# A change to a kernel

A Trainium2 kernel in raw Bass. Each change is traced through the code before it is run; then its result is given, and at the end why.

## The inputs

From the reference program:

~~~python
D_MODEL = 1024
BATCH = 1
SEQ = 1024
DEPTH = 2
GROUP_W = D_MODEL // 4
SSM_HEADS = 4
SSM_HEAD_DIM = GROUP_W // SSM_HEADS
SSM_GROUPS = 2
SSM_STATE = 128
SSM_CONV = 4
SSM_CHUNK = 128
SSM_XBC = GROUP_W + 2 * SSM_GROUPS * SSM_STATE
MLA_HEADS = 4
MLA_NOPE = 64
MLA_ROPE = 32
MLA_V = GROUP_W // MLA_HEADS
MLA_Q_RANK = 256
MLA_KV_RANK = 128
RET_HEADS = 4
RET_DK = 64
RET_DV = GROUP_W // RET_HEADS
RET_CHUNK = 128
NSA_HEADS = 4
NSA_DK = 64
NSA_DV = GROUP_W // NSA_HEADS
NSA_CMP_LEN = 32
NSA_CMP_STRIDE = 16
NSA_CMP_HID = 256
NSA_SLC_LEN = 64
NSA_TOPN = 16
NSA_WIN = 512
D_FF = 4 * D_MODEL
Q_BLOCK = 128
ROPE_THETA = 10000.0
EPS = 1e-5
NEG_INF = -1e30
FORCED_SCORE = 1e9
DEEPNORM_ALPHA = (2.0 * DEPTH) ** 0.25
DEEPNORM_BETA = (8.0 * DEPTH) ** -0.25
D_IN = sum(IN_SPLITS)
kernel_name = 'hybrid_ssd_mla_retention_nsa'
~~~

The reference program's inputs, by name, type and shape:

~~~text
x: float32 [1, 1024, 1024]
ln_emb_g: float32 [1024]
ln_emb_b: float32 [1024]
w_in: float32 [2, 1024, 3120]
conv_w: float32 [2, 4, 768]
conv_b: float32 [2, 768]
dt_bias: float32 [2, 4]
a_log: float32 [2, 4]
d_skip: float32 [2, 4]
ssm_norm_g: float32 [2, 256]
q_norm_g: float32 [2, 256]
w_uq: float32 [2, 256, 384]
kv_norm_g: float32 [2, 128]
w_ukv: float32 [2, 128, 512]
cmp_pe_k: float32 [2, 32, 64]
cmp_w1_k: float32 [2, 2048, 256]
cmp_w2_k: float32 [2, 256, 64]
cmp_pe_v: float32 [2, 32, 64]
cmp_w1_v: float32 [2, 2048, 256]
cmp_w2_v: float32 [2, 256, 64]
w_out: float32 [2, 1024, 1024]
ln1_g: float32 [2, 1024]
ln1_b: float32 [2, 1024]
w_mlp1: float32 [2, 1024, 4096]
w_mlp2: float32 [2, 4096, 1024]
ln2_g: float32 [2, 1024]
ln2_b: float32 [2, 1024]
~~~

## The kernel

This version passes the check below. Parts that the changes do not touch are left out, as marked.

~~~python
from collections import namedtuple
from contextlib import ExitStack, contextmanager
import numpy as np
import concourse.bass as bass
from concourse import mybir
F32 = mybir.dt.float32
F32R = mybir.dt.float32r
ACT = mybir.ActivationFunctionType
ALU = mybir.AluOpType
AX = mybir.AxisListType
P = 128
D = 1024
T = 1024
DEPTH = 2
NT = T // P
KT = D // P
GW = D // 4
# ... lines 18 to 22 left out
QR, KVR, ROPE, NOPE = 256, 128, 32, 64
QD = NOPE + ROPE
# ... lines 25 to 32 left out
SPLITS = dict(z=GW, xbc=XBC, dt=H, cq=QR, ckv=KVR, kr=ROPE, rq=GW, rk=GW, rv=GW, rg=GW,
              nq=GW, kc=HD, vc=HD, ks=HD, vs=HD, kw=HD, vw=HD, gate=3 * H)
COL = dict(zip(SPLITS, np.cumsum([0] + list(SPLITS.values()))[:-1].tolist()))
D_IN = sum(SPLITS.values())
# ... lines 37 to 39 left out
def shape_tables():
# ... lines 41 to 65 left out
    return {
# ... lines 67 to 70 left out
        "t_rope_mla": np.ascontiguousarray(rope(ROPE).transpose(1, 0, 2)),
# ... lines 72 to 84 left out
def phase(nc, *names):
    first = min(nc.free_semaphores)
    sems = [nc.alloc_semaphore(n, num=first + i) for i, n in enumerate(names)]
    yield namedtuple("Semaphores", names)(*sems)
    nums = [s.num for s in sems]
    assert max(nums) - min(nums) == len(nums) - 1
    nc.all_engine_barrier(sems_to_clear=range(min(nums), max(nums) + 1))
    for s in sems:
        nc.release_semaphore(s)
def ordered(eng, sem):
    done = [0]
    def step(instruction):
        done[0] += 1
        instruction.then_inc(sem, 1)
        eng.wait_ge(sem, done[0])
    return step
def tokens(ap, c0, c1):
    return ap.rearrange("(t p) c -> p t c", p=P)[:, :, c0:c1]
def weight_slot(w, c0, n):
    return w.rearrange("(k p) c -> p k c", p=P)[:, :, bass.ds(c0, n)]
def level(nc, c, name):
    gap = (HALVES_AT - nc.sbuf_base) % 1024
    if gap:
        c.enter_context(nc.sbuf_tensor(f"{name}_room", [P, gap // 4], F32))
class Norm(namedtuple("Norm", "stats mv var rstd shift power gain bias")):
    pass
def norm_tiles(nc, c, tag):
    sb = lambda n, shape: c.enter_context(nc.sbuf_tensor(f"{tag}_{n}", shape, F32))
    return Norm(sb("stats", [P, NT, 2, 6]), sb("mv", [P, NT, 2]), sb("var", [P, NT]), sb("rstd", [P, NT]),
                sb("shift", [P, NT]), sb("power", [P, 1]), sb("gain", [P, D]), sb("bias", [P, D]))
def embed(nc, x, gain, bias, h, residual, hi, lo, ahead, ident, next_w):
    with ExitStack() as c:
        n = norm_tiles(nc, c, "emb")
        tr = c.enter_context(nc.psum_tensor("emb_tr", [P, 8, 512], F32))
        s = c.enter_context(phase(nc, *(f"x_loaded{t}" for t in range(NT)), "gains_loaded", "power_set", "stats_ready", "moments_ready",
# ... lines 120 to 122 left out
        with nc.Block() as block:
            @block.sync
            def _(sp):
                for t in range(NT):
                    sp.dma_start(h[:, t, :], x[t * P:(t + 1) * P, :]).then_inc(x_loaded[t], 16)
                    if t == 1:
                        sp.dma_start(n.gain[:], gain.partition_broadcast(P)).then_inc(s.gains_loaded, 16)
                        sp.dma_start(n.bias[:], bias.partition_broadcast(P)).then_inc(s.gains_loaded, 16)
                load_first_columns(sp, ahead, next_w)
# ... lines 132 to 136 left out
            def _(dve):
# ... lines 138 to 145 left out
                def finish(t):
                    dve.wait_ge(s.centred, t + 1)
                    dve.wait_ge(s.gains_loaded, 32)
# ... lines 149 to 176 left out
            def _(pool):
                pool.memset(n.power[:], -0.5).then_inc(s.power_set, 1)
                pool.wait_ge(s.power_set, 1)
# ... lines 180 to 207 left out
            def _(pe):
                for t in range(NT):
                    pe.wait_ge(s.normed, t + 1)
                    for half in range(2):
# ... lines 212 to 214 left out
                        for j in range(4):
                            k = 4 * half + j
                            mm = pe.transpose(tr[:, g % 8, j * P:(j + 1) * P], h[:, t, k * P:(k + 1) * P], ident[:])
                        mm.then_inc(s.turned, 1)
class Ahead:
    def __init__(self, tile, sem):
        self.tile, self.sem, self.count = tile, sem, 0
    def load(self, sp, dst, src):
        sp.dma_start(dst, src).then_inc(self.sem, 16)
        self.count += 16
def load_first_columns(sp, ahead, w):
    raw = ahead.tile[:].rearrange("p (k c) -> p k c", k=KT)
    for c0, n, at in projection_groups()[0].parts:
        ahead.load(sp, raw[:, :, at:at + n], weight_slot(w["w_in"], c0, n))
# ... lines 229 to 234 stand in the diff
    w_out, w1, w2 = w["w_out"], w["w_mlp1"], w["w_mlp2"]
    last = out_rows is not None
    store_to = out_rows if last else residual
    with ExitStack() as c:
        n1 = norm_tiles(nc, c, f"norm{l}")
        tr = c.enter_context(nc.psum_tensor(f"dense{l}_tr", [P, 4, 512], F32))
        acc = c.enter_context(nc.psum_tensor(f"dense{l}_acc", [P, 4, 512], F32))
        s = c.enter_context(phase(nc, "gains_loaded", "wo_loaded0", "wo_loaded1", "wo_loaded2", "wo_loaded3", "wo_hi", "wo_lo", "y_turned", "y_hi", "y_lo", "out_ready",
                                  "h_added", "power_set", "stats_ready", "moments_ready", "var_ready", "rstd_ready",
                                  "shift_ready", "centred", "scaled", "normed", "h_turned", "h_hi", "h_lo",
                                  "w1_loaded", "w2_loaded", "w1_hi", "w1_lo", "w2_hi", "w2_lo", "hid_ready", "relu_ready",
                                  "square_ready", "a_hi", "a_lo", "down_ready", "down_added", "alpha_scaled", "h_loaded0", "h_loaded1", "h_stored"))
        h_loaded = [s.h_loaded0, s.h_loaded1]
        wo_loaded = [s.wo_loaded0, s.wo_loaded1, s.wo_loaded2, s.wo_loaded3]
        raw1 = ahead.tile[:, 0:KT * FF].rearrange("p (k f) -> p k f", k=KT)
        level(nc, c, f"mlp{l}")
        w1hi, w1lo = (c.enter_context(nc.sbuf_tensor(f"mlp{l}_{n}", [P, KT, FF], F32R)) for n in ("w1hi", "w1lo"))
# ... lines 252 to 293 left out
        def gain(dve, m):
            t = m % NT
            dve.wait_ge(s.gains_loaded, 32 * (m // NT) + 32)
# ... lines 297 to 326 left out
        def turn_h(pe, m):
# ... lines 328 to 333 left out
            for half in range(2):
# ... lines 335 to 337 left out
                for j in range(4):
                    k = 4 * half + j
                    mm = pe.transpose(tr[:, turn_bank(m, half), j * P:(j + 1) * P], h[:, t, k * P:(k + 1) * P], ident[:])
                mm.then_inc(s.h_turned, 1)
        with ExitStack() as c1:
            sb1 = lambda n, shape, dt=F32R: c1.enter_context(nc.sbuf_tensor(f"out{l}_{n}", shape, dt))
            wo_raw = sb1("raw", [P, 2, D], F32)
            wo_hi, wo_lo = sb1("whi", [P, KT, D]), sb1("wlo", [P, KT, D])
            wo_ahead = ahead.tile[:, 0:2 * D].rearrange("p (k d) -> p k d", k=2)
            raw_of = lambda k: (wo_raw if k // 2 % 2 else wo_ahead)[:, k % 2, :]
            here = lambda t: slice(t * P, (t + 1) * P)
            with nc.Block() as block:
                @block.sync
                def _(sp):
# ... lines 352 to 366 left out
                    sp.dma_start(n1.gain[:], w["ln1_g"].partition_broadcast(P)).then_inc(s.gains_loaded, 16)
                    sp.dma_start(n1.bias[:], w["ln1_b"].partition_broadcast(P)).then_inc(s.gains_loaded, 16)
# ... lines 369 to 378 left out
                def _(pool):
                    pool.memset(n1.power[:], -0.5).then_inc(s.power_set, 1)
                    pool.wait_ge(s.power_set, 1)
# ... lines 382 to 384 left out
                def _(pe):
                    def turn_y(t):
                        for half in range(2):
# ... lines 388 to 390 left out
                            for j in range(4):
                                k = 4 * half + j
                                mm = pe.transpose(tr[:, bank, j * P:(j + 1) * P], h[:, t, k * P:(k + 1) * P], ident[:])
# ... lines 394 to 425 left out
                def _(act):
# ... lines 427 to 432 left out
                    for k in range(KT):
                        if k < 2:
                            act.wait_ge(ahead.sem, ahead.count)
# ... lines 436 to 497 left out
        with ExitStack() as c1:
            sb1 = lambda n, shape, dt=F32R: c1.enter_context(nc.sbuf_tensor(f"mlp{l}_{n}", shape, dt))
            raw2 = sb1("raw2", [P, 2, D], F32)
            w2hi, w2lo = ([sb1(f"{n}{i}", [P, 2, D]) for i in range(2)] for n in ("w2hi", "w2lo"))
            ahi = [sb1(f"ahi{i}", [P, 2, T]) for i in range(2)]
            alo = [sb1(f"alo{i}", [P, 2, T]) for i in range(2)]
            square = sb1("square", [P, 2, 512], F32)
# ... lines 505 to 508 left out
            with nc.Block() as block:
                @block.sync
                def _(sp):
# ... lines 512 to 515 left out
                    for g in range(G):
# ... lines 517 to 519 left out
                        if g == 0:
                            sp.wait_ge(s.normed, NT)
                            sp.dma_start(n1.gain[:], w["ln2_g"].partition_broadcast(P)).then_inc(s.gains_loaded, 16)
                            sp.dma_start(n1.bias[:], w["ln2_b"].partition_broadcast(P)).then_inc(s.gains_loaded, 16)
                    if next_w is not None:
                        sp.wait_ge(s.w1_lo, 2 * G)
                        load_first_columns(sp, ahead, next_w)
# ... lines 527 to 736 left out
def projection_groups():
    groups = [Group(GW + H, [(COL["z"], GW, 0), (COL["dt"], H, GW)])]
    groups += [Group(2 * P, [(COL["xbc"] + 2 * P * i, 2 * P, 0)]) for i in range(XBC // (2 * P))]
    groups += [Group(GW, [(COL["rq"] + GW * i, GW, 0)]) for i in range(4)]
    half = (COL["rq"] - COL["cq"]) // 2
    groups += [Group(half, [(COL["cq"] + half * i, half, 0)]) for i in range(2)]
    groups += [Group(GW, [(COL["nq"], GW, 0)]), Group(GW, [(COL["kc"], P, 0), (COL["ks"], HD, P), (COL["kw"], HD, P + HD)])]
    groups += [Group(TOK, [(COL["vs"], HD, 0), (COL["vw"], HD, HD), (COL["gate"], 3 * H, 2 * HD)])]
    assert sum(g.width for g in groups) == D_IN
    return groups
def mixers(nc, l, proj, proj_T, tok, tab, w, ahead, ident, hi, lo, y):
# ... lines 748 to 750 left out
    GN = len(groups)
    GROUP_W = groups[0].width
    assert max(g.width for g in groups) == GROUP_W
    assert max(g.width for g in groups[GR:]) <= GW
    UX, UT = NT, NT + 2 * NC
    SLOTS = UT + NT * (GN - GR)
    GF = GN - 3
    by_features = lambda g: GF <= g < GN - 1
    SF, ST = UT + NT * (GF - GR), UT + NT * (GN - 1 - GR)
    unit_of = lambda slot: slot if slot < SF else SF + (slot - SF) // 2 if slot < ST else slot - NT
    S0, SSTEP, R0, RSTEP = UT + 1, 4, UT + 4 * NT + 1, 5
    last_unit = [NT - 1] + [UX + 4 * i + 3 for i in range(3)] + [unit_of(UT + NT * i + NT - 1) for i in range(GN - GR)]
    loaded_to = lambda g: 16 * sum(len(groups[i].parts) for i in range(g % 2 or 2, g + 1, 2))
    tag = f"mix{l}"
    with ExitStack() as c:
# ... lines 766 to 771 stand in the diff
        rows_of = lambda flat, g: flat[:, 0:KT * (GW if g else GROUP_W)].rearrange("p (k c) -> p k c", k=KT)
        whi = [rows_of((whi0, whi1)[g % 2], g) for g in range(GN)]
        wlo = [rows_of((wlo0, wlo1)[g % 2], g) for g in range(GN)]
        y_ssd, z, y_ret, stage = (y[:, :, GW * i:GW * (i + 1)] for i in range(4))
        dtr = sb("dtr", [P, NT, H])
        early = -(-nc.sbuf_base // 32) * 32
        sb("early", [P, 12 * GW + 16])
        xT = nc.alloc_sbuf_tensor_at(f"{tag}_xT", [P, 2, T + CONV - 1], F32, offset=early)
        th = nc.alloc_sbuf_tensor_at(f"{tag}_th", [P, T], F32, offset=early + 8 * (T + CONV))
        qkvg = nc.alloc_sbuf_tensor_at(f"{tag}_qkvg", [P, 3, 4 * GW], F32, offset=early)
        power, ones = sb("power", [P, H]), sb("ones", [P, P])
        upto, later, mask = sb("upto", [P, P]), sb("later", [P, P]), sb("mask", [P, H, P])
        cw, cb = sb("cw", [P, NC, CONV]), sb("cb", [P, NC])
# ... lines 785 to 792 left out
        junk, ss, rr = sb("junk", [P, GW]), sb("ss", [P, NT]), sb("rr", [P, NT])
# ... lines 794 to 799 left out
        acc = [c.enter_context(nc.psum_tensor(f"{tag}_acc{i}", [P, 512], F32)) for i in range(3)]
        newp, trp, rowsp, cbp, yp = (c.enter_context(nc.psum_tensor(f"{tag}_{n}", [P, 512], F32))
                                     for n in ("newp", "trp", "rowsp", "cbp", "yp"))
        s = c.enter_context(phase(nc, "loaded0", "loaded1", "whi_ready", "wlo_ready", "unit_done", "taken", "stored0", "stored1",
# ... lines 804 to 809 left out
                                  "squared", "meaned", "rooted", "normed",
# ... lines 811 to 814 left out
        loaded, stored = [s.loaded0, s.loaded1], [s.stored0, s.stored1]
        row_loaded = [s.row_loaded0, s.row_loaded1, s.row_loaded2]
        heads = lambda ap: ap.rearrange("p (h d) -> p h d", d=HD)
        per = lambda ap, n=HD: ap.unsqueeze(2).to_broadcast([P, H, n])
        bc = lambda ap: ap.unsqueeze(1).to_broadcast([P, NT, H])
# ... lines 820 to 822 left out
        with nc.Block() as block:
            @block.sync
            def _(sp):
                def load(g):
                    sp.wait_ge(s.wlo_ready, g)
                    for c0, n, at in groups[g].parts:
                        sp.dma_start(raw[:, :, at:at + n], weight_slot(w["w_in"], c0, n)).then_inc(loaded[g % 2], 16)
                def store(g, half):
# ... lines 831 to 837 left out
                    to = tok if g == GN - 1 else proj[:, groups[g].parts[0][0]:groups[g].parts[0][0] + n]
                    sp.dma_start(to[half * 512:(half + 1) * 512, :].rearrange("(t p) c -> p t c", p=P), here[:, :, 0:n]).then_inc(stored[half], 16)
                def load_row(t):
# ... lines 841 to 846 left out
                    sp.dma_start(qkvg[:, t % 3, :], proj[t * P:(t + 1) * P, COL["rq"]:COL["rq"] + 4 * GW]).then_inc(row_loaded[t % 3], 16)
                with nc.allow_non_contiguous_dma(reason="a few KB of conv weights, turned"):
# ... lines 849 to 852 left out
                    sp.dma_start(dst[:], src.partition_broadcast(P)).then_inc(s.consts, 16)
                for dst, name in ((upto, "t_upto"), (later, "t_later"), (mask, "t_ret_mask"), (rope, "t_rope_ret"),
                                  (kfac, "t_ret_k"), (xi, "t_ret_xi"), (chunk, "t_ret_chunk")):
                    sp.dma_start(dst[:], tab[name]).then_inc(s.tables, 16)
                for g in range(1, GR + 1):
                    load(g)
                for unit in range(UT, SLOTS):
                    g, t = GR + (unit - UT) // NT, (unit - UT) % NT
                    if t == 1 and g + 1 < GN:
                        load(g + 1)
                    if t == 3 or t == 7:
                        store(g, t // 4)
# ... lines 865 to 870 stand in the diff
            def _(pool):
                pool.memset(power[:], -0.5).then_inc(s.zeroed, 1)
                pool.memset(xT[:, 0, 0:CONV - 1], 0.0).then_inc(s.zeroed, 1)
                pool.memset(xT[:, 1, 0:CONV - 1], 0.0).then_inc(s.zeroed, 1)
                pool.memset(ones[:], 1.0).then_inc(s.zeroed, 1)
                pool.memset(rstate[:], 0.0).then_inc(s.zeroed, 1)
                pool.wait_ge(s.zeroed, 5)
                def low(g):
                    n = groups[g].width
                    pool.wait_ge(s.whi_ready, g + 1)
                    pool.tensor_tensor(wlo[g][:, :, 0:n], raw[:, :, 0:n], whi[g][:, :, 0:n].bitcast(F32),
                                       ALU.subtract).then_inc(s.wlo_ready, 1)
                for g in range(1, GR + 1):
                    low(g)
                for unit in range(UT, R0 + RSTEP * (NT + 1)):
                    if unit < SLOTS and (unit - UT) % NT == 2 and GR + 1 + (unit - UT) // NT < GN:
                        low(GR + 1 + (unit - UT) // NT)
                    t, j = chunk_at(unit - SSTEP, S0, SSTEP)
                    if j == 2:
                        pool.wait_ge(s.meaned, t + 1)
                        pool.tensor_tensor(rr[:, t:t + 1], ss[:, t:t + 1], power[:, 0:1], ALU.pow).then_inc(s.rooted, 1)
# ... lines 892 to 896 left out
            def _(pe):
# ... lines 898 to 901 left out
                def tokens_unit(unit, g, t):
                    n, b = groups[g].width, g
                    pe.wait_ge(s.wlo_ready, g + 1)
# ... lines 905 to 911 left out
                def projected_features(slot, g, j):
                    unit, cols, half, part = unit_of(slot), slice(j // 4 * P, (j // 4 + 1) * P), j // 2 % 2, j % 2
                    if part == 0:
                        pe.wait_ge(s.wlo_ready, g + 1)
# ... lines 916 to 925 left out
                def features_unit(unit, ch, half):
                    g = GX + ch // 2
                    b, cols = g, slice((ch % 2) * P, (ch % 2 + 1) * P)
                    pe.wait_ge(s.wlo_ready, g + 1)
# ... lines 930 to 944 left out
                def state_space(t, j):
                    here = slice(t * P, (t + 1) * P)
                    if j == 0:
# ... lines 948 to 950 left out
                        for ch in range(4):
                            mm = pe.transpose(trp[:, ch * P:(ch + 1) * P], xc[:, ch, here], ident[:])
# ... lines 953 to 988 left out
                def retention(t, j):
                    v = qkvg[:, t % 3, 2 * GW:3 * GW]
                    if j == 0:
# ... lines 992 to 997 left out
                        for n in range(4):
                            mm = pe.transpose(trp[:, n * P:(n + 1) * P], qk[:, t % 2, 2 * n:2 * n + 2, :], ident[:])
                        mm.then_inc(s.qk_turned, 1)
                    elif j == 1:
# ... lines 1002 to 1007 left out
                        for h in range(H):
                            rows = slice(HD * (h % 2), HD * (h % 2 + 1))
                            mm = pe.matmul((rowsp, cbp)[h % 2][:, (h // 2) * P:(h // 2 + 1) * P], qkT[rows, t % 2, 2 + h // 2, :], qkT[rows, t % 2, h // 2, :],
# ... lines 1011 to 1049 left out
                        else:
                            tokens_unit(unit_of(unit), g, t)
                    t, j = chunk_at(unit, S0, SSTEP)
                    if j is not None:
                        state_space(t, j)
                    t, j = chunk_at(unit, R0, RSTEP)
                    if j is not None:
                        retention(t, j)
            @block.scalar
            def _(act):
                def split_hi(g):
                    n = groups[g].width
# ... lines 1062 to 1068 stand in the diff
                def take_z(t):
                    act.wait_ge(s.unit_done, t + 1)
                    act.activation(z[:, t, :], acc[t % 3][:, 0:GW], ACT.Copy)
                    act.activation(dtr[:, t, :], acc[t % 3][:, GW:GW + H], ACT.Copy).then_inc(s.taken, 1)
                def take_x(ch, half):
                    unit = UX + 2 * ch + half
                    act.wait_ge(s.unit_done, unit + 1)
                    if ch >= 2:
                        act.wait_ge(s.silu_done, ch - 1)
                    cols = slice(half * 512, (half + 1) * 512)
                    act.activation(xT[:, ch % 2, CONV - 1 + half * 512:CONV - 1 + (half + 1) * 512], acc[unit % 3][:], ACT.Copy)
                    act.activation(conv[:, ch % 2, cols], acc[unit % 3][:], ACT.Identity, bias=cb[:, ch:ch + 1],
# ... lines 1081 to 1112 left out
                def square(t):
                    act.wait_ge(s.y_gated, t + 1)
                    act.activation(junk[:], y_ssd[:, t, :], ACT.Square, accum_out=ss[:, t:t + 1]).then_inc(s.squared, 1)
# ... lines 1116 to 1129 left out
                def ret_square(t):
# ... lines 1131 to 1133 left out
                    act.activation(off[:], heads(y_ret[:, t, :]), ACT.Square).then_inc(s.ret_squared, 1)
# ... lines 1135 to 1157 left out
                for unit in range(UT, R0 + RSTEP * (NT + 1)):
                    if unit < SLOTS:
                        take(unit)
                        if (unit - UT) % NT == 1 and GR + 1 + (unit - UT) // NT < GN:
# ... lines 1162 to 1177 left out
            def _(dve):
                def low_first():
                    n = groups[0].width
                    dve.wait_ge(s.whi_ready, 1)
                    dve.tensor_tensor(wlo[0][:, :, 0:n], raw[:, :, 0:n], whi[0][:, :, 0:n].bitcast(F32),
                                      ALU.subtract).then_inc(s.wlo_ready, 1)
# ... lines 1184 to 1229 left out
                def state_space(t, j):
                    b = t % 2
                    xh = heads(xb[:, b, 0:GW])
                    if j == 0:
# ... lines 1234 to 1236 left out
                        dve.tensor_tensor(E[:], rowsp[:].rearrange("p (h l) -> p h l", h=H), per(acs[:, t, :], P),
                                          ALU.subtract).then_inc(s.e_set, 1)
                        dve.wait_ge(s.e_set, t + 1)
                        dve.tensor_tensor(E[:], E[:], later[:].unsqueeze(1).to_broadcast([P, H, P]),
                                          ALU.add).then_inc(s.e_masked, 1)
                    elif j == 1:
# ... lines 1243 to 1246 left out
                        dve.tensor_tensor(xdt[:, b, :, :], xh, per(dt[:, t, :]), ALU.mult).then_inc(s.xdt_ready, 1)
                        dve.tensor_tensor(heads(y_ssd[:, t, :]), xh, per(skip[:]), ALU.mult).then_inc(s.skipped, 1)
                        dve.wait_ge(s.xdt_ready, t + 1)
                        dve.wait_ge(s.dend_ready, 1)
                        dve.tensor_tensor(xdd[:, b, :, :], xdt[:, b, :, :], per(dend[:, t, :]), ALU.mult).then_inc(s.xdd_ready, 1)
                    elif j == 2:
# ... lines 1253 to 1256 left out
                        dve.tensor_tensor(m[:].rearrange("p (g r) l -> p g r l", g=2), E[:].rearrange("p (g r) l -> p g r l", g=2),
                                          cbp[:, 0:2 * P].rearrange("p (g l) -> p g l", g=2).unsqueeze(2).to_broadcast([P, 2, 2, P]),
                                          ALU.mult).then_inc(s.m_ready, 1)
                    else:
# ... lines 1261 to 1265 left out
                        if t:
                            dve.wait_ge(s.exps_ready, 1)
                            dve.wait_ge(s.state_ready, t)
                            dve.tensor_tensor(state[:], state[:], per(etot[:, t, :]), ALU.mult).then_inc(s.state_decayed, 1)
# ... lines 1270 to 1273 left out
                def state_space_out(t):
# ... lines 1275 to 1277 left out
                    if t:
                        dve.wait_ge(s.y_out, t)
                        dve.tensor_tensor(off[:], heads(yp[:, GW:2 * GW]), per(eacs[:, t, :]), ALU.mult).then_inc(s.y_scaled, 1)
# ... lines 1281 to 1291 left out
                def state_space_mean(t):
                    dve.wait_ge(s.squared, t + 1)
                    dve.tensor_scalar(ss[:, t:t + 1], ss[:, t:t + 1], 1.0 / GW, EPS, ALU.mult, ALU.add).then_inc(s.meaned, 1)
                def state_space_norm(t):
                    dve.wait_ge(s.rooted, t + 1)
                    dve.scalar_tensor_tensor(y_ssd[:, t, :], y_ssd[:, t, :], rr[:, t:t + 1], gain[:], ALU.mult, ALU.mult).then_inc(s.normed, 1)
                def rotate(t):
                    q_in = heads(qkvg[:, t % 3, 0:2 * GW])
                    x1, x2 = q_in[:, :, 0:HD // 2], q_in[:, :, HD // 2:HD]
                    cos = rope[:, t, 0:HD // 2].unsqueeze(1).to_broadcast([P, 2 * H, HD // 2])
                    sin = rope[:, t, HD // 2:HD].unsqueeze(1).to_broadcast([P, 2 * H, HD // 2])
# ... lines 1303 to 1319 left out
                    dve.tensor_tensor(k_here, k_here, per(kfac[:]), ALU.mult).then_inc(s.k_scaled, 1)
                def retention(t, j):
# ... lines 1322 to 1330 left out
                    elif j == 2:
                        if t < NT - 1:
# ... lines 1333 to 1336 left out
                            for half in range(2):
                                rows = slice(HD * half, HD * (half + 1))
                                for n in range(2):
                                    here = rstate[rows, n, HD * half:HD * (half + 1)]
                                    new = newp[rows, n * P + HD * half:n * P + HD * (half + 1)]
                                    i = dve.scalar_tensor_tensor(here, here, chunk[rows, n:n + 1], new, ALU.mult, ALU.add)
# ... lines 1343 to 1349 left out
                    elif j == 4:
                        dve.wait_ge(s.ret_ready, t + 1)
                        dve.tensor_tensor(heads(y_ret[:, t, :]), heads(yp[:, 0:GW]), per(xi[:]), ALU.mult).then_inc(s.ret_out, 1)
# ... lines 1353 to 1359 left out
                def retention_norm(t):
                    dve.wait_ge(s.ret_rooted, t + 1)
                    y_here = heads(y_ret[:, t, :])
                    dve.tensor_tensor(y_here, y_here, per(rrr[:, t % 2, :]), ALU.mult).then_inc(s.ret_normed, 1)
# ... lines 1364 to 1401 left out
def attention(nc, l, proj, proj_T, tok, tab, w, ahead, ident, y):
# ... lines 1403 to 1406 left out
    NB = 3
    with ExitStack() as c:
        sb = lambda n, shape: c.enter_context(nc.sbuf_tensor(f"{tag}_{n}", shape, F32))
        sbr = lambda n, shape: c.enter_context(nc.sbuf_tensor(f"{tag}_{n}", shape, F32R))
        level(nc, c, tag)
        q1, q2, kh, kl = sbr("q1", [P, H, T]), sbr("q2", [P, H, T]), sbr("kh", [QD + H, H, T]), sbr("kl", [QD, H, T])
        widths = [NK, T, T]
        k1, k2, k3 = ([sbr(f"k{m}{b}", [P, widths[b]]) for b in (1, 2)] for m in (1, 2, 3))
        for m, k in enumerate((k1, k2, k3), 1):
            k.insert(0, sbr(f"k{m}0", [P, NK]))
        identr, masks = sbr("identr", [P, P]), sbr("masks", [P, 4, P])
        mask_cmp, mask_cmp_T = sbr("mask_cmp", [P, NT, NK]), sbr("mask_cmp_T", [NK, NT, P])
        pick, gates = sb("pick", [NB * H, H, P]), sb("gates", [P, NT, H, 3])
        vm = sb("vm", [P, NT, H, HD + 1])
        v = [sb("v0", [NK, HD + 1]), sb("v1", [P, NT, HD + 1]), sb("v2", [P, NT, HD + 1])]
# ... lines 1422 to 1428 stand in the diff
            ss = sb1("ss", [P, NT, 2])
            rr, power = sb1("rr", [P, NT, 2]), sb1("power", [P, 2])
            cT = sb1("cT", [P, 2, 3, P])
            qt, kt = sb1("qt", [P, NT, H, QD]), sb1("kt", [P, NT, H, QD])
            junk = qt[:].rearrange("p t h d -> p t (h d)")
            HR, HALF = ROPE // 2, NT // 2
            t1, t2, t3, t4 = (sb1(f"t{i}", [P, HALF, H + 1, HR]) for i in range(4))
            pc, up, pT = ps1("pc", [P, 2, 512]), ps1("up", [P, 4, 512]), ps1("pT", [P, 2, H, P])
# ... lines 1437 to 1458 stand in the diff
                @block.gpsimd
                def _(pool):
                    step = ordered(pool, s.pool_step)
                    def rotate(half):
                        ts = slice(HALF * half, HALF * (half + 1))
                        pool.wait_ge(s.q_out, HALF * (half + 1))
                        pool.wait_ge(s.k_out, HALF * (half + 1))
                        if half:
                            pool.wait_ge(s.rotated, 4)
# ... lines 1468 to 1474 stand in the diff
                            pool.tensor_tensor(t2[:, :, part, :], src2, sin(n), ALU.mult)
                            pool.tensor_tensor(t3[:, :, part, :], src1, sin(n), ALU.mult)
                            pool.tensor_tensor(t4[:, :, part, :], src2, cos(n), ALU.mult).then_inc(s.products, 1)
                        pool.wait_ge(s.products, 2 * half + 2)
                        key = lambda t: t[:, :, H:H + 1, :].to_broadcast([P, HALF, H, HR])
                        pool.tensor_tensor(q1, t1[:, :, 0:H, :], t2[:, :, 0:H, :], ALU.subtract).then_inc(s.rotated, 1)
                        pool.tensor_tensor(q2, t3[:, :, 0:H, :], t4[:, :, 0:H, :], ALU.add).then_inc(s.rotated, 1)
                        pool.tensor_tensor(kt[:, ts, :, NOPE:NOPE + HR], key(t1), key(t2), ALU.subtract).then_inc(s.rotated, 1)
                        pool.tensor_tensor(kt[:, ts, :, NOPE + HR:QD], key(t3), key(t4), ALU.add).then_inc(s.rotated, 1)
                    pool.memset(power[:], -0.5).then_inc(s.power_set, 1)
                    pool.memset(vm[:], 1.0).then_inc(s.filled, 1)
                    pool.wait_ge(s.power_set, 1)
                    pool.wait_ge(s.filled, 1)
                    step(pool.memset(kh[QD:QD + H, :, :].bitcast(F32), 1.0))
                    for t in range(NT):
                        pool.wait_ge(s.meaned, 2 * t + 2)
                        pool.tensor_tensor(rr[:, t, :], ss[:, t, :], power[:], ALU.pow).then_inc(s.rooted, 1)
                    pool.wait_ge(s.loaded, 48)
                    rotate(0)
                    rotate(1)
                    step(pool.tensor_copy(masks[:], masks_in[:]))
                    step(pool.tensor_copy(identr[:], ident[:]))
# ... lines 1497 to 1507 stand in the diff
                        if t:
                            pe.wait_ge(s.q_copied, t)
                        for h in range(H):
                            mm = pe.transpose(pT[0:QD, 0, h, :], qt[:, t, h, :], ident[:])
                        mm.then_inc(s.q_turned, 1)
                        if t:
                            pe.wait_ge(s.k_copied, t)
                        for h in range(H):
                            mm = pe.transpose(pT[0:QD, 1, h, :], kt[:, t, h, :], ident[:])
# ... lines 1517 to 1525 stand in the diff
                            pe.wait_ge(s.v_out, t - 1)
                        pe.matmul(pq(t), cT[:, t % 2, 0, :], wq[:, 0, :], start=True, stop=False)
                        pe.matmul(pq(t), cT[:, t % 2, 1, :], wq[:, 1, :], start=False, stop=True)
                        pe.matmul(up[:, 2 * (t % 2) + 1, :], cT[:, t % 2, 2, :], wkv[:], start=True, stop=True).then_inc(s.up_ready, 1)
                        if t + 2 < NT:
                            turn(t + 2)
                        if t == NT - 2:
                            turn_qk(0)
                    for t in range(1, NT):
                        turn_qk(t)
# ... lines 1536 to 1544 stand in the diff
                        act.activation(qt[:, t, :, :], pq(t).rearrange("p (h d) -> p h d", d=QD), ACT.Copy, scale=rr[:, t, 0:1]).then_inc(s.q_out, 1)
                        act.activation(kt[:, t, :, 0:NOPE], pkv(t)[:, :, 0:NOPE], ACT.Copy, scale=rr[:, t, 1:2]).then_inc(s.k_out, 1)
                    def highs(t):
                        act.wait_ge(s.q_turned, t + 1)
                        act.activation(q2[0:QD, :, here(t)], pT[0:QD, 0, :, :], ACT.Copy, scale=float(QD ** -0.5)).then_inc(s.q_high, 1)
                        act.wait_ge(s.k_turned, t + 1)
                        act.activation(kh[0:QD, :, here(t)], pT[0:QD, 1, :, :], ACT.Copy).then_inc(s.k_high, 1)
                    for t in range(3):
                        square(t)
                    for t in range(NT):
                        take(t)
                        if t + 3 < NT:
                            square(t + 3)
                        if t == NT - 2:
                            highs(0)
                    for t in range(1, NT):
                        highs(t)
                @block.vector
                def _(dve):
                    def mean(t):
                        dve.wait_ge(s.squared, t + 1)
                        for i, n in enumerate((QR, KVR)):
                            dve.tensor_scalar(ss[:, t, i:i + 1], ss[:, t, i:i + 1], 1.0 / n, EPS, ALU.mult, ALU.add).then_inc(s.meaned, 1)
                    def copy_c(t):
# ... lines 1569 to 1575 stand in the diff
                        dve.wait_ge(s.k_out, t + 1)
                        dve.tensor_scalar(vm[:, t, :, 0:HD], pkv(t)[:, :, NOPE:NOPE + HD], rr[:, t, 1:2], None, ALU.mult).then_inc(s.v_out, 1)
                    def lows(t):
                        dve.wait_ge(s.q_high, t + 1)
                        dve.scalar_tensor_tensor(q1[0:QD, :, here(t)], pT[0:QD, 0, :, :], QD ** -0.5, q2[0:QD, :, here(t)].bitcast(F32),
                                                 ALU.mult, ALU.subtract).then_inc(s.q_copied, 1)
# ... lines 1582 to 1591 stand in the diff
                    mean(0)
                    mean(1)
                    for t in range(NT):
                        if t + 2 < NT:
                            mean(t + 2)
                        values(t)
                        if t + 2 < NT:
                            copy_c(t + 2)
                        if t == NT - 2:
                            lows(0)
                    for t in range(1, NT):
                        lows(t)
# ... lines 1604 to 1636 left out
        def sparse_sum(i, b):
# ... lines 1638 to 1641 left out
            def mask_T(kt):
                mask = mask_cmp_T[:, i, :] if b == 0 else masks[:, 1, :] if kt == i else masks[:, 3, :] if b == 2 and kt == i - reach else None
                return None if mask is None else (slice(0, 512), mask.unsqueeze(1).to_broadcast([width, H, P]))
# ... lines 1645 to 1670 left out
        RING = 4
# ... lines 1672 to 1674 left out
        with ExitStack() as c1:
            sb1 = lambda n, shape: c1.enter_context(nc.sbuf_tensor(f"{tag}_{n}", shape, F32))
            ps1 = lambda n, shape: c1.enter_context(nc.psum_tensor(f"{tag}_{n}", shape, F32))
            PT, sumT = sb1("PT", [P, 3, 512]), sb1("sumT", [HD + 1, 2, 512])
            parts = [sb1("parts_mla", [P, RING, H, 2]), sb1("parts_nsa", [P, RING, NB * H, 2])]
            negm, rows, scaled = sb1("negm", [P, RING, NB * H]), sb1("rows", [P, 2, H]), sb1("scaled", [P, 2, H, HD])
            raw_q = sb1("raw_q", [P, H, 512])
            raw_k = raw_q[:].rearrange("p h t -> p (h t)").rearrange("p (b t) -> p b t", b=2)
            raw_t, kvT, u = sb1("raw_t", [P, NT, TOK]), sb1("kvT", [P, T]), sb1("u", [P, 2, NG, CMP_STRIDE])
            w1_own, w2 = sb1("w1", [P, CMP_STRIDE // 2, CMP_HID]), sb1("w2", [P, 2, 2, HD])
            w1_ahead = ahead.tile[:, 0:CMP_STRIDE // 2 * CMP_HID].rearrange("p (j c) -> p j c", c=CMP_HID)
            w1 = [w1_own, w1_ahead, w1_own, w1_ahead]
            pe_in, peT = sb1("pe_in", [CMP_LEN, P]), sb1("peT", [P, CMP_LEN])
            th, hid = sb1("th", [P, 2, 2, NCMP]), sb1("hid", [P, 2, 2, NCMP])
            table, any_cmp, qrows = sb1("table", [P, T]), sb1("any_cmp", [P, NT]), sb1("qrows", [2, H, NT])
# ... lines 1690 to 1693 left out
            s = c1.enter_context(phase(nc, "parts_set", "scored", "part_max", "max_ready", "m_turned", "m_placed", "scored_T", "exp_ready",
# ... lines 1695 to 1701 left out
            with nc.Block() as block:
                @block.sync
                def _(sp):
# ... lines 1705 to 1726 left out
                    sp.dma_start(raw_t[:], tokens(tok, 0, TOK)).then_inc(s.t_loaded, 16)
# ... lines 1728 to 1743 left out
                    load_first_rows(sp, ahead, w)
# ... lines 1745 to 1787 left out
                def _(pe):
# ... lines 1789 to 1813 left out
                    def turn_maxima(u):
# ... lines 1815 to 1817 left out
                        pe.transpose(maxT[0:rows_of(u), 0:P], negm[:, u % RING, 0:rows_of(u)], ident[:]).then_inc(s.m_turned, 1)
# ... lines 1819 to 1844 left out
                    def turn_sum(m):
# ... lines 1846 to 1850 left out
                        for j in range(4):
                            mm = pe.transpose(out[:, j, :], sumT[:, m % 2, j * P:(j + 1) * P], ident[0:HD + 1, 0:HD + 1])
# ... lines 1853 to 1884 left out
                    for n in range(len(steps)):
# ... lines 1886 to 1890 left out
                        if n == 1:
                            pe.wait_ge(s.pe_loaded, 32)
                            pe.transpose(back[:, 0:CMP_LEN], pe_in[:], ident[0:CMP_LEN, 0:CMP_LEN]).then_inc(s.pe_turned, 1)
# ... lines 1894 to 1948 left out
                def _(dve):
# ... lines 1950 to 1966 left out
                    def place(u_):
                        R = rows_of(u_)
                        dve.wait_ge(s.m_turned, u_ + 1)
                        dve.tensor_tensor(m_rows(u_), maxT[0:R, 0:P].unsqueeze(1).to_broadcast([R, H, P]), pick[0:R], ALU.mult).then_inc(s.m_placed, 1)
                    added, factored = [0], [0]
                    def write(m):
                        q = sums[m]
                        f = rows[:, m % 2, :]
# ... lines 1975 to 1982 left out
                        fb = f.unsqueeze(2).to_broadcast([P, H, HD])
# ... lines 1984 to 2000 left out
                    for n in range(len(steps)):
# ... lines 2002 to 2008 left out
                        if n == CMP0 - 1:
                            dve.wait_ge(s.kv_loaded, 16)
                            dve.wait_ge(s.pe_copied, 1)
                            for g0 in range(2):
                                dve.tensor_tensor(u[:, g0, :, :], kvT[:].rearrange("p (n j) -> p n j", j=CMP_STRIDE),
                                                  peT[:, g0 * CMP_STRIDE:(g0 + 1) * CMP_STRIDE].unsqueeze(1).to_broadcast([P, NG, CMP_STRIDE]),
# ... lines 2015 to 2020 left out
                        if n == FIRST_HALF + 5:
# ... lines 2022 to 2025 left out
                            dve.tensor_tensor(gates[:, :, :, 0], gates[:, :, :, 0], any_cmp[:].unsqueeze(2).to_broadcast([P, NT, H]),
# ... lines 2027 to 2043 left out
def hybrid_layers(nc, a, tab, out):
    proj = nc.dram_tensor("projections", (T, D_IN), F32).ap()
# ... lines 2046 to 2048 left out
    with ExitStack() as c:
        ident = c.enter_context(nc.sbuf_tensor("ident", [P, P], F32))
        h = c.enter_context(nc.sbuf_tensor("h", [P, NT, D], F32))
        ahead = Ahead(c.enter_context(nc.sbuf_tensor("ahead", [P, KT * (GW + H)], F32)), nc.alloc_semaphore("ahead"))
# ... lines 2053 to 2057 left out
        with phase(nc, "ident_loaded") as s, nc.Block() as block:
            @block.sync
            def _(sp):
                sp.dma_start(ident[:], tab["t_ident"]).then_inc(s.ident_loaded, 16)
                sp.wait_ge(s.ident_loaded, 16)
        weights = [{n: a[n][l] for n in a if n not in ("x", "ln_emb_g", "ln_emb_b")} for l in range(DEPTH)]
        with halves("embed"):
            embed(nc, a["x"][0], a["ln_emb_g"], a["ln_emb_b"], h, residual, hi, lo, ahead, ident, weights[0])
        for l, w in enumerate(weights):
            last = l == DEPTH - 1
            with halves(f"mixers{l}"):
                mixers(nc, l, proj, proj_T, tok, tab, w, ahead, ident, hi, lo, h)
            attention(nc, l, proj, proj_T, tok, tab, w, ahead, ident, h)
            with halves(f"dense{l}"):
                dense(nc, l, w, h, residual, hi, lo, ahead, ident, out[0] if last else None, None if last else weights[l + 1])
_INS = ["x", "ln_emb_g", "ln_emb_b", "w_in", "conv_w", "conv_b", "dt_bias", "a_log", "d_skip", "ssm_norm_g",
        "q_norm_g", "w_uq", "kv_norm_g", "w_ukv", "cmp_pe_k", "cmp_w1_k", "cmp_w2_k", "cmp_pe_v", "cmp_w1_v",
# ... lines 2075 to 2086 left out
~~~

## The check

Each version is built for the chip and then run in the instruction-level simulator with its race detector on. The run must end, and the outputs must be finite and agree with the reference within bounds. A version can fail by a data race, a semaphore race, a deadlock, NaN or inf, wrong values, a read of memory that it has not written, or a refusal by the build. The simulator fills memory that was never written with NaN and refuses most reads of bytes that still belong to an earlier tile.

## Change 1, to the kernel above

~~~diff
--- before.py
+++ after.py
@@ -229,6 +229,10 @@
 def load_first_rows(sp, ahead, w):
     for k in range(2):
         ahead.load(sp, ahead.tile[:, k * D:(k + 1) * D], w["w_out"][k * P:(k + 1) * P, :])
+LAT = QR + KVR + ROPE
+def load_first_latents(sp, ahead, proj):
+    rows = tokens(proj, COL["cq"], COL["cq"] + LAT)
+    ahead.load(sp, ahead.tile[:, 0:NT // 2 * LAT].rearrange("p (t c) -> p t c", c=LAT), rows[:, 0:NT // 2, :])
 FF = 2 * P
 G = DFF // FF
 def dense(nc, l, w, h, residual, hi, lo, ahead, ident, out_rows, next_w):
@@ -766,6 +770,7 @@
         sb = lambda n, shape, dt=F32: c.enter_context(nc.sbuf_tensor(f"{tag}_{n}", shape, dt))
         place = -(-nc.sbuf_base // 32) * 32
         xc, conv = sb("xc", [P, NC, T]), sb("conv", [P, 2, T])
+        first_columns = ahead.count
         raw = ahead.tile[:].rearrange("p (k c) -> p k c", k=KT)
         level(nc, c, tag)
         whi1, wlo1, whi0, wlo0 = (sb(n, [P, KT * pitch], F32R) for n, pitch in (("whi1", GW), ("wlo1", GW), ("whi0", GROUP_W), ("wlo0", GROUP_W)))
@@ -865,6 +870,8 @@
                     row, j = chunk_at(unit + 4, R0, RSTEP)
                     if j == 0:
                         load_row(row)
+                sp.wait_ge(s.wlo_ready, GN)
+                load_first_latents(sp, ahead, proj)
                 sp.wait_ge(s.stored0, 16 * (GN - GR))
                 sp.wait_ge(s.stored1, 16 * (GN - GR))
             @block.gpsimd
@@ -1062,7 +1069,7 @@
                     if g:
                         act.wait_ge(loaded[g % 2], loaded_to(g))
                     else:
-                        act.wait_ge(ahead.sem, ahead.count)
+                        act.wait_ge(ahead.sem, first_columns)
                     if g >= 2:
                         act.wait_ge(s.unit_done, last_unit[g - 2] + 1)
                     act.activation(whi[g][:, :, 0:n], raw[:, :, 0:n], ACT.Copy).then_inc(s.whi_ready, 1)
@@ -1422,7 +1429,8 @@
         with ExitStack() as c1:
             sb1 = lambda n, shape: c1.enter_context(nc.sbuf_tensor(f"{tag}_{n}", shape, F32))
             ps1 = lambda n, shape: c1.enter_context(nc.psum_tensor(f"{tag}_{n}", shape, F32))
-            lat = sb1("lat", [P, NT, QR + KVR + ROPE])
+            lats = [ahead.tile[:, 0:NT // 2 * LAT].rearrange("p (t c) -> p t c", c=LAT), sb1("lat", [P, NT // 2, LAT])[:]]
+            lat_of = lambda t: lats[t // HALF][:, t % HALF, :]
             rope = sb1("rope", [P, NT, ROPE])
             wq, wkv = sb1("wq", [P, 2, H * QD]), sb1("wkv", [P, H * (NOPE + HD)])
             gq, gkv = sb1("gq", [P, 2]), sb1("gkv", [P, 1])
@@ -1437,22 +1445,20 @@
             pq = lambda t: up[:, 2 * (t % 2), 0:H * QD]
             pkv = lambda t: up[:, 2 * (t % 2) + 1, :].rearrange("p (h d) -> p h d", h=H)
             masks_in = sb1("masks_in", [P, 4, P])
-            s = c1.enter_context(phase(nc, "lat_loaded0", "lat_loaded1", "weights_loaded", "loaded", "squared", "meaned", "rooted", "filled",
-                                       "power_set", "weighted", "c_turned", "c_copied", "up_ready", "q_out", "k_out", "v_out",
+            s = c1.enter_context(phase(nc, "lat_loaded", "gains_loaded", "weights_loaded", "loaded", "squared", "meaned", "rooted", "filled",
+                                       "power_set", "c_turned", "c_copied", "up_ready", "q_out", "k_out", "v_out",
                                        "products", "rotated", "q_turned", "k_turned", "q_high", "k_high", "q_copied", "k_copied", "pool_step"))
-            lat_loaded = [s.lat_loaded0, s.lat_loaded1]
+            lat_ready = lambda eng, t: eng.wait_ge(s.lat_loaded, 16) if t >= HALF else eng.wait_ge(ahead.sem, ahead.count)
             here = lambda t: slice(t * P, (t + 1) * P)
             with nc.Block() as block:
                 @block.sync
                 def _(sp):
-                    rows = tokens(proj, COL["cq"], COL["rq"])
-                    sp.dma_start(lat[:, 0:HALF, :], rows[:, 0:HALF, :]).then_inc(s.lat_loaded0, 16)
+                    with nc.allow_non_contiguous_dma(reason="384 gains, one per partition"):
+                        sp.dma_start(gq[:], w["q_norm_g"].rearrange("(k p) -> p k", p=P)).then_inc(s.gains_loaded, 16)
+                        sp.dma_start(gkv[:], w["kv_norm_g"].rearrange("(k p) -> p k", p=P)).then_inc(s.gains_loaded, 16)
                     sp.dma_start(wq[:], w["w_uq"].rearrange("(k p) n -> p k n", p=P)).then_inc(s.weights_loaded, 16)
                     sp.dma_start(wkv[:], w["w_ukv"]).then_inc(s.weights_loaded, 16)
-                    with nc.allow_non_contiguous_dma(reason="384 gains, one per partition"):
-                        sp.dma_start(gq[:], w["q_norm_g"].rearrange("(k p) -> p k", p=P)).then_inc(s.weights_loaded, 16)
-                        sp.dma_start(gkv[:], w["kv_norm_g"].rearrange("(k p) -> p k", p=P)).then_inc(s.weights_loaded, 16)
-                    sp.dma_start(lat[:, HALF:NT, :], rows[:, HALF:NT, :]).then_inc(s.lat_loaded1, 16)
+                    sp.dma_start(lats[1], tokens(proj, COL["cq"], COL["cq"] + LAT)[:, HALF:NT, :]).then_inc(s.lat_loaded, 16)
                     sp.dma_start(rope[:], tab["t_rope_mla"]).then_inc(s.loaded, 16)
                     sp.dma_start(masks_in[:], tab["t_masks"]).then_inc(s.loaded, 16)
                     sp.dma_start(pick[:], tab["t_pick"]).then_inc(s.loaded, 16)
@@ -1468,7 +1474,7 @@
                         cos = lambda n: rope[:, ts, 0:HR].unsqueeze(2).to_broadcast([P, HALF, n, HR])
                         sin = lambda n: rope[:, ts, HR:ROPE].unsqueeze(2).to_broadcast([P, HALF, n, HR])
                         q1, q2 = qt[:, ts, :, NOPE:NOPE + HR], qt[:, ts, :, NOPE + HR:QD]
-                        kr = lat[:, ts, QR + KVR:].unsqueeze(2)
+                        kr = lats[half][:, :, QR + KVR:].unsqueeze(2)
                         for src1, src2, a0, n in ((q1, q2, 0, H), (kr[:, :, :, 0:HR], kr[:, :, :, HR:ROPE], H, 1)):
                             part = slice(a0, a0 + n)
                             pool.tensor_tensor(t1[:, :, part, :], src1, cos(n), ALU.mult)
@@ -1497,11 +1503,11 @@
                 @block.tensor
                 def _(pe):
                     def turn(t):
-                        pe.wait_ge(lat_loaded[t // HALF], 16)
+                        lat_ready(pe, t)
                         if t >= 2:
-                            pe.wait_ge(s.c_copied, t - 1)
+                            pe.wait_ge(s.c_copied, 2 * t - 2)
                         for k in range(3):
-                            mm = pe.transpose(pc[:, t % 2, k * P:(k + 1) * P], lat[:, t, k * P:(k + 1) * P], ident[:])
+                            mm = pe.transpose(pc[:, t % 2, k * P:(k + 1) * P], lat_of(t)[:, k * P:(k + 1) * P], ident[:])
                         mm.then_inc(s.c_turned, 1)
                     def turn_qk(t):
                         pe.wait_ge(s.rotated, 4 * (t // HALF) + 4)
@@ -1517,9 +1523,9 @@
                         mm.then_inc(s.k_turned, 1)
                     turn(0)
                     turn(1)
-                    pe.wait_ge(s.weighted, 3)
+                    pe.wait_ge(s.weights_loaded, 32)
                     for t in range(NT):
-                        pe.wait_ge(s.c_copied, t + 1)
+                        pe.wait_ge(s.c_copied, 2 * t + 2)
                         if t >= 2:
                             pe.wait_ge(s.q_out, t - 1)
                             pe.wait_ge(s.k_out, t - 1)
@@ -1536,9 +1542,9 @@
                 @block.scalar
                 def _(act):
                     def square(t):
-                        act.wait_ge(lat_loaded[t // HALF], 16)
-                        act.activation(junk[:, t, 0:QR], lat[:, t, 0:QR], ACT.Square, accum_out=ss[:, t, 0:1])
-                        act.activation(junk[:, t, QR:QR + KVR], lat[:, t, QR:QR + KVR], ACT.Square, accum_out=ss[:, t, 1:2]).then_inc(s.squared, 1)
+                        lat_ready(act, t)
+                        act.activation(junk[:, t, 0:QR], lat_of(t)[:, 0:QR], ACT.Square, accum_out=ss[:, t, 0:1])
+                        act.activation(junk[:, t, QR:QR + KVR], lat_of(t)[:, QR:QR + KVR], ACT.Square, accum_out=ss[:, t, 1:2]).then_inc(s.squared, 1)
                     def take(t):
                         act.wait_ge(s.up_ready, t + 1)
                         act.wait_ge(s.rooted, t + 1)
@@ -1569,7 +1575,11 @@
                         dve.wait_ge(s.c_turned, t + 1)
                         if t >= 2:
                             dve.wait_ge(s.up_ready, t - 1)
-                        dve.tensor_copy(cT[:, t % 2, :, :], pc[:, t % 2, 0:3 * P].rearrange("p (k n) -> p k n", k=3)).then_inc(s.c_copied, 1)
+                        for k in range(3):
+                            g = gq[:, k:k + 1] if k < 2 else gkv[:, 0:1]
+                            mm = dve.tensor_scalar(cT[:, t % 2, k, :], pc[:, t % 2, k * P:(k + 1) * P], g, None, ALU.mult)
+                            if k:
+                                mm.then_inc(s.c_copied, 1)
                     def values(t):
                         dve.wait_ge(s.up_ready, t + 1)
                         dve.wait_ge(s.rooted, t + 1)
@@ -1582,10 +1592,7 @@
                         dve.wait_ge(s.k_high, t + 1)
                         dve.tensor_tensor(kl[:, :, here(t)], pT[0:QD, 1, :, :], kh[0:QD, :, here(t)].bitcast(F32),
                                           ALU.subtract).then_inc(s.k_copied, 1)
-                    dve.wait_ge(s.weights_loaded, 64)
-                    for k in range(2):
-                        dve.tensor_scalar(wq[:, k, :], wq[:, k, :], gq[:, k:k + 1], None, ALU.mult).then_inc(s.weighted, 1)
-                    dve.tensor_scalar(wkv[:], wkv[:], gkv[:, 0:1], None, ALU.mult).then_inc(s.weighted, 1)
+                    dve.wait_ge(s.gains_loaded, 32)
                     dve.wait_ge(s.filled, 1)
                     copy_c(0)
                     copy_c(1)
~~~

### Trace

1. The diff, hunk by hunk.
- `LAT` = 256+128+32 = 416. `load_first_latents` copies `proj` token tiles 0–3, columns `cq`…`cq+416`, into `ahead.tile[:, 0:1664]`, on `ahead.sem`.
- `mixers`: `first_columns = ahead.count` is captured early.
- `mixers` SP: a wait on `wlo_ready` ≥ `GN`, then the new load, before the two final `stored` waits.
- `mixers` ACT: `split_hi(0)` waits `first_columns`.
- `attention`: `lats` is a view of `ahead.tile` plus a new [P,4,416] tile; `lat_of` picks a tile.
- Semaphores: `lat_loaded` and `gains_loaded` are new; `weighted` and the two old latent semaphores go. The SP loads are reordered.
- Pool: `kr` comes from `lats[half]`.
- PE: `lat_ready`, `c_copied` thresholds doubled, and `weights_loaded` 32 in place of `weighted` 3.
- ACT: `square` reads `lat_of`.
- DVE: `copy_c` becomes three gain-scaled copies with two increments; the weight scaling is removed.

2. Shapes and names. The ahead tile holds 8·(256+4) = 2080 floats and the view needs 4·416 = 1664. Both DMA sides are [128,4,416]. `HALF` is assigned after the `lat_of` lambda but before any call, and equals `NT // 2` = 4. `COL["cq"] + LAT` equals `COL["rq"]`, because cq, ckv and kr are adjacent. The `lat` tile halves, so SBUF use falls. `kr` is [P,4,1,32], matching the old slice.

3. Is the ahead tile free when the latents land? The groups are: one z/dt, XBC/256 = 3, four rq, two of width 208, nq, kc, tok; `GN` = 13. `wlo_ready` receives one from `low_first`. Pool's `low(1)`…`low(GR)` and then `low(GR+1)`…`low(12)` give twelve more. The total is exactly 13, so the wait is reachable only after `low(12)`. That instruction waited `whi_ready` 13, which follows ACT's read of `raw` for group 12, and that read waited for load 12 to land. Every reader and writer of `raw` is before the new DMA.

4. Can that wait hang? SP has already issued load 12 (at t == 1 of group 11's units) and all stores, through `store(12, 1)`. The split of group 12 needs only earlier PE units. The row loads also precede the wait. No engine needs anything that SP issues later, so no cycle forms.

5. Have the `proj` rows been written when they are read? This is the sharper question, since SP's waits on `stored0` and `stored1` stand after the new load, and the Trainium skill's "DMA: Bandwidth & Descriptors" says that two DMAs are unordered even on one queue. The bytes come from `store(8, 0)` and `store(9, 0)`: columns 0–207 and 208–415 of the block, rows 0–511. The source of each token store is a half of the one buffer `stage`, and `stored[half]` has one increment per group. Groups 10, 11 and 12 refill that same buffer. A refill must wait for the earlier store's completion, and SP's `store(10..12, ·)` must wait for the refill before issuing. Those waits stand in lines 831–837 and in the `take` bodies, which are left out. The printed structure (`stored0` counted to 16·9, a single `stage`) fits the chain: `store(9, 0)` complete, refill, taken, `store(12, 0)` issued, latents load. Three later groups separate them. No printed line contradicts it; it remains the least visible ordering.

6. Trace-time count. The sync block is traced before the scalar block, so `ahead.count` is 16 higher when `split_hi` is built. The old expression would demand the latents before group 0 and hang. `act.wait_ge(ahead.sem, first_columns)` uses the value captured before the block, when `ahead.count` covers only embed's or dense's column loads. The latents' increment is issued only after `wlo_ready` 13, itself after `whi_ready` 1, so it cannot satisfy the first-column wait early.

7. Crossing the phase end. The barrier clears only the phase's contiguous numbers; `ahead.sem` is allocated outside, as for `load_first_columns`. The DMA may still be in flight in attention's first block. It writes only `ahead.tile`, a persistent tile. Tiles 0–3 are read after `ahead.sem` ≥ `ahead.count` on PE and on ACT. `load_first_rows` is traced in a later block, so the count in the lambda is the one with the latents. The later `w1_ahead` load writes over `ahead.tile` in a later block, after the first block's readers end.

8. Pool has no latent wait of its own for `kr`. Before rotating it waits `meaned` 2t+2 for all t up to 7, thus 16. DVE's `mean(7)` waits `squared` 8, and ACT's `square(0)` and `square(4)` waited on the two latent sources. Both halves are ordered before `rotate(0)` and `rotate(1)`.

9. `c_copied` by hand. Each `copy_c(t)` increments at k = 1 and k = 2. The copy at k = 0 has no increment, but it precedes k = 1 on the same engine. The skill's VectorE page says that an op does not start until the pipe empties unless it is not held, and warns that the drain is no visibility fence for a same-engine read. Here the reader is PE, behind the increments of two later ops with the same start quadrants, and "PSUM — Partial Sum Buffer" calls the VectorE queue strict FIFO, with engine-attached updates firing on completion. The same shape of trailing increment stands in Pool's four products. PE at t = 0 waits 2, at t = 3 waits 8, at t = 7 waits 16; the total is 16. `turn(2)` waits 2, which is `copy_c(0)` whole; `turn(7)` waits 12, which is `copy_c(5)`. So no bank of `pc` is written while DVE reads it.

10. `cT` slot reuse: `copy_c(t)` still waits `up_ready` t-1, meaning the matmuls of t-2 are done. With t = 2 that is tile 0; with t = 7 it is tile 5. All three matmuls precede that increment on PE.

11. Removed block. Its waits were `weights_loaded` 64 on DVE and `weighted` 3 on PE. PE now waits `weights_loaded` 32, the sum of the `wq` and `wkv` loads, before its first matmul. DVE waits `gains_loaded` 32, the sum of `gq` and `gkv`, before `copy_c(0)`. Each is a full total, so no partial DMA count can pass. The DVE wait on `filled` remains for `vm`.

12. Values and legality. Partition p of `cT[:, ·, k, :]` is latent feature 128k+p. `gq` is loaded as "(k p) -> p k", so `gq[:, k:k+1]` is its gain; index 2 is the KV block, with `gkv`. Scaling the contracted feature of the stationary operand equals scaling that weight row. The squares still read unscaled latents and `kr` is untouched. `tensor_scalar` has one PSUM input and a [P,1] SBUF scalar in fp32, which is legal on VectorE.

13. Order in attention: DVE runs `copy_c(0)`, `copy_c(1)` and then the means; PE needs only turns, weights and those copies. ACT's `square(0..2)` needs only `ahead.sem`. No new cross-wait is circular.

14. Weighing. The riskiest new access is the read of `proj` by `load_first_latents` ahead of the final `stored` waits. It rests on the reuse of `stage` by groups 10–12 before SP's last stores, partly in unprinted lines. The reuse of `ahead.tile` is closed by `sp.wait_ge(s.wlo_ready, GN)`. All counts balance and the arithmetic is equivalent, so the forecast is that it passes.

Verdict before the run: it passes the check (chance of passing: 86 in 100).

### Result

The version passed the check. It also gave the right result on a Trainium2 chip.

## Why change 1 passed

A near version deadlocked:

~~~text
DeadlockException: Deadlock detected!
simulate(): machine quiescent with 70 timeline(s) still parked — deadlock:
  core 0 I-3238: parked on SemWait { wait: SyncWait { sync_type: semaphore, id: 100, ant_name: Some("ahead"), wait_mode: sem_ge_imm, wait_value: Some(48), wait_reg: None }, receive_overhead_ns: 8 }
  core 0 I-3700: parked on SemWait { wait: SyncWait { sync_type: semaphore, id: 103, ant_name: Some("whi_ready"), wait_mode: sem_ge_imm, wait_value: Some(1), wait_reg: None }, receive_overhead_ns: 7 }
[cut]
~~~

From that version to this one:

~~~diff
--- before.py
+++ after.py
@@ -771,4 +771,5 @@
         place = -(-nc.sbuf_base // 32) * 32
         xc, conv = sb("xc", [P, NC, T]), sb("conv", [P, 2, T])
+        first_columns = ahead.count
         raw = ahead.tile[:].rearrange("p (k c) -> p k c", k=KT)
         level(nc, c, tag)
@@ -1069,5 +1070,5 @@
                         act.wait_ge(loaded[g % 2], loaded_to(g))
                     else:
-                        act.wait_ge(ahead.sem, ahead.count)
+                        act.wait_ge(ahead.sem, first_columns)
                     if g >= 2:
                         act.wait_ge(s.unit_done, last_unit[g - 2] + 1)
~~~

The easiest place to break was the target of group 0's wait in `mixers`. `Ahead.load` adds 16 to `ahead.count` while the program is being written. The SP body, with its new `load_first_latents(sp, ahead, proj)`, is written before the ACT body that holds `split_hi`.

In layer 0 the first columns are two loads, so 32; the latents make 48. The near version still had `act.wait_ge(ahead.sem, ahead.count)`, and its message shows a wait on `ahead` for 48. The other printed wait is on `whi_ready` for 1, likely DVE's `low_first`. The message names no engines.

The cycle follows from the code. The latent load stands behind `sp.wait_ge(s.wlo_ready, GN)`, `wlo_ready` needs `whi_ready`, and the first `whi_ready` needs `split_hi(0)` past its wait.

`first_columns = ahead.count`, taken before the block, keeps the wait at 32. The deciding rule comes from the code: the Python counter holds what has been written so far, not what the wait needs.

Reuse of the tile is kept right by the `GN` = 13 wait: `low_first` and twelve `low` calls give exactly 13, so the last read of `raw` is over.

The trace in hindsight. The forecast was right. Step 6 decided it: it foresaw that the old expression would ask for the latents before group 0 and hang, which the near version's run confirms.

Step 6 is false in "`ahead.count` covers only embed's or dense's column loads". That holds in layer 0, where it is 32. In layer 1 the count is cumulative and also includes layer 0's latents (16) and `load_first_rows` (32). The captured wait is still met, since all of those were issued earlier.

Step 5 rested on left-out lines for the source buffer of the stores and its refill waits. The passing run reports no race on `proj`, but the line that orders it stays unseen. Step 14 ranked that doubt above the wait that the near version broke.

To carry over. When a load that advances a counter kept in Python is added to a block, check each wait written later that reads the counter: where the new load depends on that wait, the wait must use the value its own data needs.
